# A change to a kernel

A Trainium2 kernel in raw Bass. Each change is traced through the code before it is run; then its result is given, and at the end why.

## The inputs

From the reference program:

~~~python
D_MODEL = 1024
BATCH = 1
SEQ = 256
DEPTH = 2
N_EVEN = (DEPTH + 1) // 2
N_ODD = DEPTH // 2
GLA_HEADS = 4
GLA_DK = 64
GLA_DV = 128
GLA_GATE_RANK = 16
GLA_GATE_TAU = 16.0
GLA_CHUNK = 64
DSA_HEADS = 4
DSA_HEAD_DIM = 128
IDX_HEADS = 8
IDX_DIM = 64
DSA_TOPK = 256
POOL_WINDOWS = (2, 4, 8, 16)
POOL_GROUPS = 4
POOL_CH = 128
SB_HEADS = 4
SB_HEAD_DIM = 128
BLOCK_Q = 128
ROPE_THETA = 10000.0
NORM_EPS = 1e-6
D_FF = ((8 * D_MODEL + 3 * 256 - 1) // (3 * 256)) * 256
AB_SPLITS = (GLA_HEADS * GLA_DK, GLA_HEADS * GLA_DK, GLA_HEADS * GLA_DV, GLA_GATE_RANK,
             GLA_HEADS * GLA_DV,
             DSA_HEADS * DSA_HEAD_DIM, DSA_HEADS * DSA_HEAD_DIM, DSA_HEADS * DSA_HEAD_DIM,
             IDX_HEADS * IDX_DIM, IDX_DIM, IDX_HEADS)
AB_IN = sum(AB_SPLITS)
D_MIX_AB = GLA_HEADS * GLA_DV + DSA_HEADS * DSA_HEAD_DIM
CD_SPLITS = (POOL_GROUPS * POOL_CH, SB_HEADS * SB_HEAD_DIM, SB_HEADS * SB_HEAD_DIM,
             SB_HEADS * SB_HEAD_DIM)
def setup_inputs(seed=0):
    out = dict(first_inputs(seed))
    for name, value in second_inputs(seed + 1).items():
        if name != "x":
            out[name + "_2"] = value
    return out
def setup_inputs(seed=0):
    import zlib
    import numpy as np
    out = dict(_drawn_inputs(seed))
    spreads = {}
    factors = {'gla_gate_b': 8.0,
     'dsa_q_norm': 5.413,
     'dsa_k_norm': 6.76,
     'sb_q_norm': 5.036,
     'sb_k_norm': 4.875,
     'lambda_q1_2': 6.035,
     'lambda_k1_2': 5.227,
     'lambda_q2_2': 2.91,
     'attn_subln_g_2': 4.968,
     'ffn_norm_g_2': 4.506,
     'final_norm_g_2': 2.716}
    for name, (base, spread) in spreads.items():
        noise = np.random.default_rng([zlib.crc32(name.encode()), seed]).standard_normal(out[name].shape)
        drawn = base * np.exp(spread * noise) if base else spread * noise
        out[name] = __import__('jax').numpy.asarray(drawn.astype(out[name].dtype))
    for name, factor in factors.items():
        out[name] = (out[name] * factor).astype(out[name].dtype)
    return out
~~~

## The kernel

This version passes the check below. Parts that the changes do not touch are left out, as marked.

~~~python
import math
import concourse.bass as bass
from concourse import mybir
from concourse.alu_op_type import AluOpType as ALU
F32 = mybir.dt.float32
F32R = mybir.dt.float32r
I32 = mybir.dt.int32
ACT = mybir.ActivationFunctionType
AX = mybir.AxisListType.X
T = 256
M = 16
L = T + M
# ... lines 13 to 21 left out
E_N = 16
CAP = 2 * L // E_N
# ... lines 24 to 27 left out
NP = 64 + CAP
# ... lines 29 to 32 left out
CONSTS = [
    ("ones", 128), ("eps", 1), ("one", 1), ("inv", 2), ("ident", 128), ("before", 128), ("iota", CAP),
# ... lines 35 to 43 left out
    at, out = 0, {}
# ... lines 45 to 51 left out
CFIRST = COFF["ident"][0]
# ... lines 53 to 84 left out
for _e in range(1, E_N):
# ... lines 86 to 128 left out
        self.t, self.full, self.n, self.taken, self.before, self.done = t, full, n, taken, before, done
    def v(self, *shape):
        a = self.t[:, 0:math.prod(shape)]
        if len(shape) == 1:
            return a
        if len(shape) == 2:
            return a.rearrange("p (a b) -> p a b", b=shape[1])
        return a.rearrange("p (a b c) -> p a b c", b=shape[1], c=shape[2])
class Banks:
    def __init__(self, nc):
        self.t = [nc.alloc_psum_tensor(f"P{i}", [128, 512], F32) for i in range(NBANK)]
        self.full = [nc.alloc_semaphore(f"full{i}") for i in range(NBANK)]
        self.taken = [nc.alloc_semaphore(f"taken{i}") for i in range(NBANK)]
        self.n_full, self.n_taken = [0] * NBANK, [0] * NBANK
        self.turn, self.held, self.uses = 0, {}, {}
    def take(self, key, takers=1, hold=False):
# ... lines 145 to 148 left out
        before = self.n_taken[i]
        self.n_full[i] += 1
        self.n_taken[i] += takers
# ... lines 152 to 163 left out
    def v(self, a, b):
        return self.t[:, 0:a * b].rearrange("p (a b) -> p a b", b=b)
# ... lines 166 to 184 left out
        self.t, self.at = t, 0
# ... lines 186 to 210 left out
class Kit:
# ... lines 212 to 307 left out
    def tokens_of(self, e, c):
        return self.ex.XG[:, e % 2, c, :]
# ... lines 310 to 392 left out
class ExpertViews:
    def __init__(self, s):
# ... lines 395 to 399 left out
        self.OH = s.take(3, E_N * CAP)
# ... lines 401 to 403 left out
        s.at = 2432
        self.EX = [s.take(SLOT, at=s.at), s.take(SLOT, at=s.at + SLOT)]
        o = s.at + 2 * SLOT
        self.OG, self.OGT, self.Y = s.take(3, E_N * 64), s.take(8, L), s.take(2, D)
        assert s.at <= o, s.at
        s.at = o
        self.XF = s.take(2, D, at=s.at)
        self.FT = s.take(3, D)
        self.XG = s.take(2, KC, CAP)
        s.at = 14336
        self.EX.append(s.take(SLOT, at=s.at))
        s.at += SLOT
        odd = s.take(16, CAP)
        hidden = s.take(2, 512)
        self.HT, self.SG = hidden[0:CAP], hidden[64:64 + CAP]
        self.XT = s.take(512)
        self.HD = [s.take(16, CAP), odd]
        self.ss, self.fr = s.take(2, 2), s.take(2, 4)
        assert s.at <= 21440, s.at
def pe_bank(nc, k, key, takers=1, hold=False):
    u = k.banks.take(key, takers, hold)
    if u.before:
        nc.tensor.wait_ge(u.taken, u.before)
    return u
def pe_busy(nc, k, u, n, cols=256):
    for _ in range(n):
        nc.tensor.matmul(u.t[:, 0:cols], k.cc("ones"), k.C[:, 0:cols], start=True, stop=True)
def pe_chunk(nc, k, key, wap, j, h, n, hn=None, busy=0):
    u = pe_bank(nc, k, key)
    pe_busy(nc, k, u, busy)
# ... lines 434 to 436 left out
        ins = nc.tensor.matmul(u.t[:, 0:n], wap[:, c, j * 128:(j + 1) * 128], h[:, c, :], start=c == 0, stop=c == KC - 1)
# ... lines 438 to 442 left out
        ins = nc.tensor.matmul(u.t[0:m, :], h[:, c, r:r + m], wap[:, c, :], start=c == 0, stop=c == KC - 1)
# ... lines 444 to 481 left out
        ins = pe.matmul(u.t[:, 0:n], wl[:, m, :], mh[:, m, :], start=False, stop=m == KC - 1)
# ... lines 483 to 501 left out
def pe_ab(nc, k):
    pe, s, v, P, ring = nc.tensor, k.sem, k.ab, k.banks, k.ring
# ... lines 504 to 506 left out
    def ada(i, busy=4):
        w = ring["ada", 0, i]
        u = pe_bank(nc, k, ("ada", i))
        pe_busy(nc, k, u, busy, 128)
# ... lines 511 to 516 left out
    def ada_turned(n, i, busy=2):
        t = P["ada", i]
        u = pe_bank(nc, k, ("ada_t", i))
        pe_busy(nc, k, u, busy, 128)
# ... lines 521 to 542 left out
    un = pe_bank(nc, k, "narrow", takers=2, hold=True)
# ... lines 544 to 554 left out
    u = pe_bank(nc, k, "gate", takers=2)
# ... lines 556 to 558 left out
        ins = pe.matmul(u.t[:, 256 * i:256 * i + 256], v.G1[0:17, i * 128:(i + 1) * 128], k.GUP[0:17, :], start=True, stop=True)
# ... lines 560 to 571 left out
    for i in range(2):
        ins = pe.transpose(u.v(2, 8)[:, i, :], v.IWR[0:8, i * 128:(i + 1) * 128], k.cc("ident")[0:8, 0:8])
# ... lines 574 to 604 left out
    for i in range(2):
        for p in range(2):
            ins = pe.transpose(u.v(2, 2, 128)[:, i, p, :], KDf[:, p, i * 128:(i + 1) * 128], k.cc("ident"))
# ... lines 608 to 678 left out
        per = 512 // nk
# ... lines 680 to 688 left out
    def turned(i):
        LG = v.LG1 if i else v.LG0
        pe.wait_ge(s["softmax"], 4 if i else 8)
        for j in range(i + 1):
            u = pe_bank(nc, k, ("pt", i, j))
            for hd in range(4):
                ins = pe.transpose(u.v(4, 128)[:, hd, :], LG[:, hd, j * 128:(j + 1) * 128], k.cc("ident"))
# ... lines 696 to 715 left out
    turned(1)
    last_gate(0)
    turned(0)
# ... lines 719 to 742 left out
def pe_ffn(nc, k, layer):
    pe, s, v, P = nc.tensor, k.sem, k.ffn[layer], k.banks
# ... lines 745 to 758 left out
    def gate_up_first():
        uses = [pe_bank(nc, k, ("raw", layer, n), takers=2) for n in range(4)]
# ... lines 761 to 810 left out
    for i in range(1, 11):
        gate_up(i)
        if i == 1:
            bb += [pe_bank(nc, k, ("ffn", layer, j), takers=2, hold=True) for j in range(4)]
        down(i - 1)
    down(10)
def pe_cd(nc, k):
    pe, s, v, P, ring = nc.tensor, k.sem, k.cd, k.banks, k.ring
# ... lines 819 to 825 left out
    def first():
        uses = [pe_bank(nc, k, ("sq", j), takers=2) for j in range(4)]
        P.turn = P.held["ffn", 0, 0]
# ... lines 829 to 884 left out
    after = k.cc("after")
# ... lines 886 to 907 left out
def pe_diff(nc, k):
    pe, s, v, P, ring = nc.tensor, k.sem, k.diff, k.banks, k.ring
# ... lines 910 to 925 left out
        P.turn = P.held["ffn", 1, 0]
# ... lines 927 to 993 left out
    def turn_p(hd):
        P0 = v.PB[hd % 2][0]
        for j, (kr, km) in enumerate(TILES):
            u = pe_bank(nc, k, ("turn", hd, j))
            for i, (r, m) in enumerate(TILES):
                if j == 0:
                    pe.wait_ge(s["asoft"], 12 * hd + 4 * i + 4)
                ins = pe.transpose(u.t[0:km, r:r + m], P0[0:m, i, kr:kr + km], k.cc("ident")[0:m, 0:m])
# ... lines 1002 to 1032 left out
    chunk("cx", 3)
    pv(1)
    attend(3)
    chunk("cc", 0)
    turn_p(2)
    subln(1)
    chunk("cc", 1)
    pv(2)
    chunk("cc", 2)
    turn_p(3)
    subln(2)
    chunk("cc", 3)
    pv(3)
    chunk("cb", 0)
    subln(3)
    for j in range(1, 4):
        chunk("cb", j)
    pe.wait_ge(s["onorm"], 4)
    for j in range(4):
        t = P["cb", j]
        pe.wait_ge(t.taken, t.done)
    pe_out_proj(nc, k, "diff", v.MIX, L)
def pe_experts(nc, k):
    pe, s, v, P, ring = nc.tensor, k.sem, k.ex, k.banks, k.ring
    ident, ones = k.cc("ident"), k.cc("ones")
    u = pe_bank(nc, k, "router")
    pe.wait_ge(s["routed"], 1)
    for c in range(KC):
        t, o = P["diff", "out", c], 32 * (c % 4)
        pe.wait_ge(t.taken, t.done)
        a, n = KC * L + SMALL * c, 2 * SMALL if c < 4 else SMALL
        ins = pe.matmul(u.t[o:o + n, 0:L], k.HWC[:, a:a + n], k.X[:, c, :], start=c < 4, stop=c >= 4)
    ins.then_inc(u.full, 1)
    u = pe_bank(nc, k, ("rms", "ffn2"))
    pe.wait_ge(s["squares"], 6 * OUT_STATS.index("ffn2") + 6)
    for i, (r, m) in enumerate(TILES):
        pe.matmul(u.t[:, i:i + 1], k.HWC[:, r:r + 128], ones[:, 0:1], start=i == 0, stop=False, skip_group_check=True)
    pe.wait_ge(s["square"], SQ["ffn2"] + KC)
    for i, (r, m) in enumerate(TILES):
        ins = pe.matmul(u.t[0:m, i:i + 1], k.H[:, KC - 1, r:r + m], ones[:, 0:1], start=False, stop=True, skip_group_check=True)
    ins.then_inc(u.full, 1)
    u = pe_bank(nc, k, "route")
    t = P["router"]
    pe.wait_ge(t.taken, t.done)
    pe.wait_ge(s["sel"], 1)
    for i, (r, m) in enumerate(TILES):
        ins = pe.matmul(u.v(3, 16)[0:m, i, :], v.LG[:, r:r + m], v.SEL, start=True, stop=True)
    ins.then_inc(u.full, 1)
    def turn_tokens(i):
        r, m = TILES[i]
        for half in range(2):
            u = pe_bank(nc, k, ("tokens", i, half))
            for c in range(4):
                ins = pe.transpose(u.t[0:m, c * 128:(c + 1) * 128], k.X[:, half * 4 + c, r:r + m], ident)
            ins.then_inc(u.full, 1)
    turn_tokens(0)
    turn_tokens(1)
    u = pe_bank(nc, k, "affinity")
    for i, (r, m) in enumerate(TILES):
        pe.wait_ge(s["raff"], 2 * i + 2)
        ins = pe.transpose(u.t[0:16, r:r + m], v.AFF[0:m, i, :], ident[0:m, 0:m])
    ins.then_inc(u.full, 1)
    turn_tokens(2)
    u = pe_bank(nc, k, "picked")
    pe_busy(nc, k, u, 11)
    pe.wait_ge(s["rtop"], 10)
    for i, (r, m) in enumerate(TILES):
        ins = pe.transpose(u.v(3, 16)[0:m, i, :], v.WK[0:16, 6 + r:6 + r + m], ident[0:16, 0:16])
    ins.then_inc(u.full, 1)
    u = pe_bank(nc, k, "rank")
    pe_busy(nc, k, u, 1)
    t = P["picked"]
    pe.wait_ge(t.taken, t.done)
    for i, (r, m) in enumerate(TILES):
        for j in range(i + 1):
            km = TILES[j][1]
            lt = k.cc("before")[0:km, 0:m] if j == i else ones[0:km, 0:m]
            ins = pe.matmul(u.v(3, 16)[0:m, i, :], lt, v.MSK[0:km, j, :], start=j == 0, stop=j == i)
    ins.then_inc(u.full, 1)
    for i in range(3):
# ... lines 1113 to 1138 stand in the diff
            pe.wait_ge(s["og"], i + 1)
            ins = pe.transpose(u.t[0:NP, r:r + m], v.OG[0:m, i, g * 128:g * 128 + NP], ident[0:m, 0:m])
        ins.then_inc(u.full, 1)
    def gate_up(e, i):
        wg, wu = k.weight_at("g", e, i), k.weight_at("u", e, i)
        u = pe_bank(nc, k, ("egu", e, i))
        pe.wait_ge(wg.sem, wg.n)
        pieces = (e, i) == (E_N - 1, 3)
        if not pieces:
            pe.wait_ge(wu.sem, wu.n)
# ... lines 1149 to 1154 stand in the diff
                t = P["turned", e, c // 4]
                pe.wait_ge(t.taken, t.done)
            xs = k.tokens_of(e, c)
            pe.matmul(u.t[0:CAP, :], xs, wg.v(KC, 512)[:, c, :], start=c == 0, stop=c == KC - 1)
            ins = pe.matmul(u.t[64:64 + CAP, :], xs, wu.v(KC, 512)[:, c, :], start=c == 0, stop=c == KC - 1)
            if c + 1 in PIECES.get(("g", e, i), ())[1:-1]:
                ins.then_inc(s["first_used"], 1)
        ins.then_inc(u.full, 1)
        wg.left = wu.left = (u.full, u.n)
    def turn_hidden(e, i):
        u = pe_bank(nc, k, ("eturn", e, i))
        t = P["egu", e, i]
        pe.wait_ge(t.taken, t.done)
        for j in range(4):
            ins = pe.transpose(u.t[:, j * CAP:(j + 1) * CAP], v.HT[:, i % 2, j * 128:(j + 1) * 128], ident[0:CAP, 0:CAP])
        ins.then_inc(u.full, 1)
    def down(e, i, u):
        w = k.weight_at("d", e, i)
        pieces = e == E_N - 1 and i >= 2
        if not pieces:
            pe.wait_ge(w.sem, w.n)
        t = P["eturn", e, i]
        pe.wait_ge(t.taken, t.done)
        for c in range(4):
            if pieces and (i == 3 or c % 2 == 0):
                pe.wait_ge(s[f"last{c // 2 if i == 2 else 2 + c}"], 16)
            hs = v.HD[e % 2][:, 4 * i + c, :]
            first, end = i == 0 and c == 0, i == 3 and c == 3
            pe.matmul(u.t[0:CAP, :], hs, w.v(4, 1024)[:, c, 0:512], start=first, stop=end)
            ins = pe.matmul(u.t[64:64 + CAP, :], hs, w.v(4, 1024)[:, c, 512:1024], start=first, stop=end)
            if e == 0 and c < 3:
                ins.then_inc(s["first_used"], 1)
        if i < 3:
            ins.then_inc(s["edown"], 1)
            w.left = (s["edown"], 3 * e + i + 1)
        else:
            ins.then_inc(u.full, 1)
            w.left = (u.full, u.n)
    def combine(g):
        pe.wait_ge(P["eo", 2 * g + 1].taken, P["eo", 2 * g + 1].done)
        pe.wait_ge(P["back", g].taken, P["back", g].done)
        for c in range(KC):
            u = pe_bank(nc, k, ("comb", g, c))
            pe.matmul(u.t[:, 0:L], v.Y[0:NP, g % 2, c * 128:(c + 1) * 128], v.OGT[0:NP, g, :], start=True, stop=True).then_inc(u.full, 1)
    def turn_residual(i):
        t = P["comb", 6, KC - 1]
        pe.wait_ge(t.taken, t.done)
        for half in range(2):
            u = pe_bank(nc, k, ("fin", i, half), hold=True)
            for c in range(4):
                pe.matmul(u.t[:, c * 128:(c + 1) * 128], k.X[:, 4 * half + c, M + 128 * i:M + 128 * i + 128], ident,
                          start=c == 0, stop=False, skip_group_check=True)
    def combine_last():
        t = P["eo", E_N - 1]
        pe.wait_ge(t.taken, t.done)
        pe.wait_ge(P["back", 7].taken, P["back", 7].done)
        for i in range(2):
            for half in range(2):
# ... lines 1213 to 1220 stand in the diff
            back_map(e - 1)
        if e in COMBINE_AT:
            combine(COMBINE_AT[e])
        for i in range(1, 4):
            if e == E_N - 1 and i < 3:
                turn_residual(i - 1)
            gate_up(e, i)
            turn_hidden(e, i - 1)
        u = pe_bank(nc, k, ("eo", e), takers=2, hold=True)
# ... lines 1230 to 1240 stand in the diff
    pe_ab(nc, k)
    pe_ffn(nc, k, 0)
    pe_cd(nc, k)
    pe_ffn(nc, k, 1)
    pe_diff(nc, k)
    pe_experts(nc, k)
def act_table(nc, n):
    nc.scalar.add_instruction(mybir.InstLoadActFuncSet(
        name=nc.get_next_instruction_name(), engine=mybir.EngineType.Activation, act_func_set_id=n, ins=[], outs=[]))
def act_out(nc, u, dst, src, f=ACT.Copy, **kw):
    nc.scalar.wait_ge(u.full, u.n)
    nc.scalar.activation(dst, src, f, **kw).then_inc(u.taken, 1)
def act_rms(nc, k, name, ps, n, a):
    i, s, u = RMS_AT[name], k.sem, k.banks["rms", name]
    nc.scalar.wait_ge(u.full, u.n)
    nc.scalar.activation(a, ps, ACT.Ln, bias=k.cc("eps"), scale=1.0 / n).then_inc(s["ln"], 1)
    nc.scalar.wait_ge(s["ln"], 2 * i + 1)
    nc.scalar.activation(a, a, ACT.Exp, scale=-0.5).then_inc(s["ln"], 1)
def act_stat(nc, k, name, c0):
    act_rms(nc, k, name, k.banks["rms", name].t[:, 0:L - c0], D, k.RS[:, 2, 0:L - c0])
def act_head_square(nc, k, name, m):
    i, h, s, u, a = RMS_AT[name], HEADS.index(name), k.sem, k.banks["rms", name], m[3]
    nc.scalar.wait_ge(u.full, u.n)
    nc.scalar.activation(a, u.t[:, :], ACT.Ln, bias=k.cc("eps"), scale=1.0 / 128).then_inc(s["ln"], 1)
    nc.scalar.activation(m[2], u.t[:, :], ACT.Identity, bias=k.cc("eps"), scale=1.0 / 128).then_inc(u.taken, 1)
    nc.scalar.wait_ge(s["ln"], 2 * i + 1)
    nc.scalar.activation(a, a, ACT.Exp, scale=-0.5).then_inc(s["ln"], 1)
    nc.scalar.wait_ge(s["ln"], 2 * i + 2)
    nc.scalar.activation(m[1], a, ACT.Square).then_inc(s["lnsq"], 1)
def act_head(nc, k, name, m):
    act_rms(nc, k, name, k.banks["rms", name].t[:, :], 128, m[3])
def act_square(nc, k, c0, c, u=None, n=None):
    if u is not None:
        nc.scalar.wait_ge(u.taken, u.done if n is None else n)
    nc.scalar.activation(k.H[:, c, c0:L], k.X[:, c, c0:L], ACT.Square).then_inc(k.sem["square"], 1)
def act_swap(nc, k, dst, src, rows):
    for z in range(0, 128, 2 * rows):
        nc.scalar.activation(dst[z:z + rows], src[z + rows:z + 2 * rows], ACT.Copy).then_inc(k.sem["swap"], 1)
        nc.scalar.activation(dst[z + rows:z + 2 * rows], src[z:z + rows], ACT.Copy).then_inc(k.sem["swap"], 1)
def act_shift(nc, k, name, layer):
    nc.scalar.wait_ge(k.sem["sa"], sa_done(layer, 0))
    for c in range(KC):
        nc.scalar.wait_ge(k.sem["hs"], HS[name] + c + 1)
        h = k.H[:, c, M:L]
        nc.scalar.activation(h, h, ACT.Identity, bias=k.shift(layer, 0)[:, c:c + 1]).then_inc(k.sem["hn"], 1)
def act_ab(nc, k, high):
    act, s, v, P = nc.scalar, k.sem, k.ab, k.banks
    act_table(nc, SET_SILU)
    act.wait_ge(s["cols_in"], 16)
    act.wait_ge(s["czeros"], 1)
    act.activation(k.C32[:, :, 0:1], k.C8.rearrange("p (a b) -> p a b", b=1), ACT.Silu).then_inc(s["cols"], 1)
    act_table(nc, SET_EXP)
    act.wait_ge(s["x"], 16)
    for c in range(KC):
        act_square(nc, k, M, c)
    act_stat(nc, k, "mix0", M)
    for c in range(KC):
        if c % 4 == 0:
            act.wait_ge(s["sa"], 1 + c // 4)
            u = P["ada_t", c // 4]
            act.wait_ge(u.taken, u.done)
        act.wait_ge(s["xr"], c + 1)
        h = k.H[:, c, M:L]
        act.activation(h, h, ACT.Identity, bias=k.shift(0, 0)[:, c:c + 1], scale=k.SA[:, 0, c:c + 1]).then_inc(s["hn"], 1)
    u = P["narrow"]
    act.wait_ge(s["g1one"], 1)
    act_out(nc, u, v.G1[0:16, :], u.t[0:16, 0:T])
    act_out(nc, u, v.IWR[0:8, :], u.t[32:40, 0:T], scale=(8.0 ** -0.5) * (64.0 ** -0.5))
    act_out(nc, P["ik"], v.IK[:, 0, :], P["ik"].t[:, 0:T])
    u = P["gate"]
    act_out(nc, u, v.GT, u.t[:, :], ACT.Abs)
    act.wait_ge(u.taken, u.done - 1)
    act.activation(v.GT, v.GT, ACT.Exp, scale=-1.0).then_inc(s["gate_a"], 1)
    act.wait_ge(s["gate_a"], 1)
    act.activation(v.GT, v.GT, ACT.Ln, bias=k.cc("one")).then_inc(s["gate_a"], 1)
    act_table(nc, SET_SIN)
    act.wait_ge(s["angle"], 10)
    act.activation(flat(v.SIN), v.AN, ACT.Sin).then_inc(s["trig"], 1)
    act.wait_ge(s["angle"], 12)
    act.activation(flat(v.COS), v.AK, ACT.Sin).then_inc(s["trig"], 1)
# ... lines 1321 to 1324 left out
    def chunk(name, j, dst, scale=1.0):
        act_out(nc, P[name, j], dst, P[name, j].t[:, 0:T], scale=scale)
    chunk("iq", 0, v.IQ[:, 0, :])
    act_out(nc, P["iw"], v.IW, P["iw"].v(2, 8))
# ... lines 1329 to 1335 left out
    act_out(nc, u, v.BT.rearrange("p a b -> p (a b)"), u.t[:, :])
# ... lines 1337 to 1351 left out
    for i in range(2):
        act_out(nc, P["gv", i], v.V[:, i, :], P["gv", i].t[:, :])
    act_out(nc, P["kdt"], v.TR[:, 1, :], P["kdt"].t[:, :])
    def relu(i, grp):
# ... lines 1356 to 1358 left out
        for par in range(2):
            u = P["score", i, grp, par]
            act_out(nc, u, v.RL[:, par * 2:par * 2 + 2, 0:nk], u.v(2, nk), ACT.Relu)
# ... lines 1362 to 1370 left out
    for par in range(2):
        act_out(nc, P["gla_o", par], OTv[:, :, par, :], P["gla_o", par].v(2, T))
# ... lines 1373 to 1393 left out
    act_out(nc, P["dv", 0], v.VA[:, 0, :], P["dv", 0].t[:, :])
    for z in range(2):
        act_head_square(nc, k, f"dk{z}", v.norms[z])
    act_out(nc, P["dv", 1], v.VA[:, 1, :], P["dv", 1].t[:, :])
# ... lines 1398 to 1413 left out
    def turned(i):
        for j in range(i + 1):
            o = 8 * (1 - i) + 4 * j
            act_out(nc, P["pt", i, j], v.PT[:, o:o + 4, :], P["pt", i, j].v(4, 128))
    act_head(nc, k, "go0", v.gated[0])
    turned(1)
    act_head(nc, k, "go1", v.gated[1])
    turned(0)
    chunk("gr", 2, v.RL[:, 2, :])
    for i in (1, 0):
        act_out(nc, P["av", i], v.MIX[:, 4:8, i * 128:(i + 1) * 128], P["av", i].v(4, 128))
# ... lines 1425 to 1501 left out
    act, s, v, P = nc.scalar, k.sem, k.ffn[layer], k.banks
# ... lines 1503 to 1548 left out
    act, s, v, P = nc.scalar, k.sem, k.cd, k.banks
# ... lines 1550 to 1557 left out
    act, s, v, P = nc.scalar, k.sem, k.diff, k.banks
# ... lines 1559 to 1567 left out
def act_cd(nc, k, high):
    act, s, v, P = nc.scalar, k.sem, k.cd, k.banks
    act_stat(nc, k, "mix1", M)
    act_shift(nc, k, "mix1", 1)
    def chunk(name, j, dst):
        act_out(nc, P[name, j], dst, P[name, j].t[:, 0:T])
# ... lines 1574 to 1634 left out
    act_out(nc, P["sv", 0], v.V[:, 0, :], P["sv", 0].t[:, :])
# ... lines 1636 to 1639 left out
    act_out(nc, P["sv", 1], v.V[:, 1, :], P["sv", 1].t[:, :])
    for g in range(4):
        act_out(nc, P["pooled", g], v.MIX[:, g, :], P["pooled", g].t[:, 0:T], scale=k.vv("pool_scale", g, g + 1))
    for hd in range(4):
        act_out(nc, P["values", hd], v.MIX[:, 4 + hd, :], P["values", hd].t[:, 0:T])
# ... lines 1645 to 1653 left out
def act_diff(nc, k, split):
    act, s, v, P = nc.scalar, k.sem, k.diff, k.banks
    act_stat(nc, k, "mix2", 0)
    act_out(nc, P["lam"], v.LM[:, 2:4], P["lam"].t[:, 0:2], ACT.Exp)
    def chunk(name, j, dst):
        act_out(nc, P[name, j], dst, P[name, j].t[:, 0:L])
    def rows(i):
        r, m = TILES[i]
        act_out(nc, P["v2", i], v.V[0:m, i, :], P["v2", i].t[0:m, :], scale=v.RT[0:m, i:i + 1])
# ... lines 1663 to 1672 left out
    def turn_p(hd):
# ... lines 1674 to 1676 left out
        for j, (kr, km) in enumerate(TILES):
            act_out(nc, P["turn", hd, j], v.AT[0:km, hd % 2, j, :], P["turn", hd, j].t[0:km, 0:L])
    def pv(hd):
        u = P["pv", hd]
        act_out(nc, u, v.OT[:, hd, :], u.t[:, 0:L])
# ... lines 1682 to 1686 left out
        act_rms(nc, k, f"sl{hd}", P["rms", f"sl{hd}"].t[:, 0:L], 128, v.bufs[hd % 2][:, 3, 0:L])
    for j in range(4):
        chunk("q2", j, v.Q[:, j, :])
        split.upto(NSPLIT + j + 1)
    for j in range(4):
        chunk("k2", j, v.K[:, j, :])
        split.upto(NSPLIT + j + 5)
    u = P["rt"]
    act.wait_ge(u.full, u.n)
    act.activation(v.RT[:, 0:2], u.t[:, 0:2], ACT.Copy).then_inc(s["rooted_t"], 1)
    act.activation(v.RT[0:16, 2:3], u.t[0:16, 2:3], ACT.Copy).then_inc(u.taken, 1)
    act.wait_ge(s["rooted_t"], 1)
    act.wait_ge(u.taken, u.done)
    rows(0)
    attend(0)
    rows(1)
    rows(2)
    split.upto(16)
    attend(1)
    split.upto(17)
    chunk("cx", 0, v.CX[:, 0, :])
    split.upto(18)
    turn_p(0)
    chunk("cx", 1, v.CX[:, 1, :])
    split.upto(19)
    act.wait_ge(s["drope"], 7)
    pv(0)
    split.upto(20)
    attend(2)
    chunk("cx", 2, v.CX[:, 2, :])
    split.upto(21)
    turn_p(1)
    subln(0)
    chunk("cx", 3, v.CX[:, 3, :])
    split.upto(22)
    act.wait_ge(s["drope"], 8)
    pv(1)
    attend(3)
    turn_p(2)
    split.upto(23)
    subln(1)
    pv(2)
    split.upto(24)
    turn_p(3)
    subln(2)
    pv(3)
    subln(3)
    act.wait_ge(*k.split_left[18])
    act_out_high(nc, k, "diff", 0)
    for c in range(3):
        act.wait_ge(s["onorm"], c + 1)
        act_mix_high(nc, k, "diff", v.MIX, c)
    act.wait_ge(*k.split_left[22])
    act_out_high(nc, k, "diff", 1)
    act.wait_ge(s["onorm"], 4)
    act_mix_high(nc, k, "diff", v.MIX, 3)
    for j in range(4):
        u = P["cb", j]
        act.wait_ge(u.taken, u.done)
        act_mix_high(nc, k, "diff", v.MIX, 4 + j)
    act.wait_ge(*k.split_left[23])
    act_out_high(nc, k, "diff", 2)
    for c in range(KC):
        act_out_next(nc, k, "diff", c)
        act_square(nc, k, 0, c, P["diff", "out", c])
def act_experts(nc, k):
    act, s, v, P = nc.scalar, k.sem, k.ex, k.banks
    act_out(nc, P["router"], v.LG, P["router"].t[:, 0:L])
    act_rms(nc, k, "ffn2", P["rms", "ffn2"].t[:, 0:3], D, v.RQ[:, 2, :])
    u, roots = P["route"], v.RQ[:, 0, :]
    act.wait_ge(u.full, u.n)
    act.wait_ge(s["rscaled"], 1)
    for i, (r, m) in enumerate(TILES):
        act.activation(v.AFF[0:m, i, :], u.v(3, 16)[0:m, i, :], ACT.Exp, bias=v.mx[0:m, i:i + 1], scale=roots[0:m, i:i + 1],
                       accum_out=v.sm[0:m, i:i + 1]).then_inc(s["rexp"] if i < 2 else u.taken, 1)
    def turn_tokens(i):
        m = TILES[i][1]
        for half in range(2):
            act_out(nc, P["tokens", i, half], v.FT[0:m, i, half * 512:half * 512 + 512], P["tokens", i, half].t[0:m, :],
                    scale=roots[0:m, i:i + 1])
# ... lines 1767 to 1774 stand in the diff
        if 4 * e + i >= 2:
            t = P["egu", e, i - 2] if i >= 2 else P["egu", e - 1, i + 2]
            act.wait_ge(t.taken, t.done)
        act.activation(v.SG[:, i % 2, :], u.t[0:CAP, :], ACT.Silu).then_inc(s["esilu"], 1)
    act_table(nc, SET_SILU)
    pick(0)
    for e in range(E_N):
        gate(e, 0)
        if 1 <= e <= 8:
            act_out(nc, P["back", e - 1], v.OGT[0:NP, e - 1, :], P["back", e - 1].t[0:NP, 0:L])
        for i in range(1, 4):
            gate(e, i)
        if e < E_N - 1:
            t = P["turned", e, 1]
            act.wait_ge(t.full, t.n)
            pick(e + 1)
        else:
            act_table(nc, SET_EXP)
        u, g, r = P["eo", e], e // 2, 64 * (e % 2)
        act.wait_ge(u.full, u.n)
        if e == 0:
            act.wait_ge(s["yzero"], 1)
        if g >= 2:
            t = P["comb", g - 2, KC - 1]
            act.wait_ge(t.full, t.n)
        act.activation(v.Y[r:r + CAP, g % 2, 0:512], u.t[0:CAP, :], ACT.Copy).then_inc(u.taken, 1)
    def squares(i, half):
        u, n = P["fin", i, half], 2 * i + half
        act.wait_ge(u.full, u.n)
        act.activation(k.HWC[:, 512 * n:512 * n + 512], u.t[:, :], ACT.Square, accum_out=v.ss[:, i, half:half + 1]).then_inc(u.taken, 1)
    def root(i):
        a = v.fr[:, i, 1:2]
        act.wait_ge(s["fin_rs"], 5 * i + 1)
        act.activation(a, v.fr[:, i, 0:1], ACT.Ln, bias=k.cc("eps"), scale=1.0 / D).then_inc(s["fin_root"], 1)
        act.wait_ge(s["fin_root"], 2 * i + 1)
        act.activation(a, a, ACT.Exp, scale=-0.5).then_inc(s["fin_root"], 1)
    def final(i):
        x = v.XF[:, i, 512:1024]
        act.wait_ge(s["weighed"], 2 * i + 2)
        act.wait_ge(s["fin_rs"], 5 * i + 5)
        act.activation(x, x, ACT.Identity, scale=v.fr[:, i, 3:4]).then_inc(s["final_a"], 1)
    squares(0, 0)
    squares(0, 1)
    squares(1, 0)
    root(0)
    squares(1, 1)
    root(1)
    final(0)
    final(1)
def scalar_program(nc, k):
    high, split = [ActHigh(nc, k, layer) for layer in range(2)], ActSplit(nc, k)
    act_ab(nc, k, high[0])
    act_ffn(nc, k, 0, high[0], split)
    act_cd(nc, k, high[1])
    act_ffn(nc, k, 1, high[1], split)
    act_diff(nc, k, split)
    act_experts(nc, k)
def dve_rms_begin(nc, k, name, ps, n, r, v, a):
    i, s, u = RMS_AT[name], k.sem, k.banks["rms", name]
    nc.vector.wait_ge(s["ln"], 2 * i + 1)
    nc.vector.tensor_scalar(v, ps, 1.0 / n, EPS, ALU.mult, ALU.add).then_inc(u.taken, 1)
    nc.vector.wait_ge(s["ln"], 2 * i + 2)
    nc.vector.tensor_tensor(r, a, a, ALU.mult).then_inc(s["rs"], 1)
def dve_rms_end(nc, k, name, r, v, a):
    i, s, u = RMS_AT[name], k.sem, k.banks["rms", name]
    nc.vector.wait_ge(u.taken, u.done)
    nc.vector.wait_ge(s["rs"], rms_done(name) - 2)
    nc.vector.scalar_tensor_tensor(out=v, in0=v, scalar=-0.5, in1=r, op0=ALU.mult, op1=ALU.mult).then_inc(s["rs"], 1)
    nc.vector.wait_ge(s["rs"], rms_done(name) - 1)
    nc.vector.scalar_tensor_tensor(out=r, in0=v, scalar=1.5, in1=a, op0=ALU.add, op1=ALU.mult).then_inc(s["rs"], 1)
def dve_rms(nc, k, name, ps, n, r, v, a):
    dve_rms_begin(nc, k, name, ps, n, r, v, a)
    dve_rms_end(nc, k, name, r, v, a)
def rms_done(name):
    n = RMS_AT[name] + 1
    return 3 * n - sum(x in HEADS for x in RMS[:n])
def dve_stat(nc, k, name, c0):
    n = L - c0
    dve_rms(nc, k, name, k.banks["rms", name].t[:, 0:n], D, k.RS[:, 0, 0:n], k.RS[:, 1, 0:n], k.RS[:, 2, 0:n])
def dve_heads(nc, k, name, bufs, src, weight):
    def begin(z):
        m, n = bufs[z], f"{name}{z}"
        dve_rms_begin(nc, k, n, k.banks["rms", n].t[:, :], 128, m[1], m[2], m[3])
    def end(z):
        m, n, x = bufs[z], f"{name}{z}", src[:, 512 * z:512 * z + 512]
        dve_rms_end(nc, k, n, m[1], m[2], m[3])
        nc.vector.wait_ge(k.sem["rs"], rms_done(n))
        nc.vector.scalar_tensor_tensor(out=x, in0=x, scalar=weight, in1=m[1], op0=ALU.mult, op1=ALU.mult).then_inc(k.sem["norm"], 1)
    begin(0)
    end(0)
    begin(1)
    end(1)
def dve_heads_refine(nc, k, name, bufs, src, weight, *half):
    s, dve = k.sem, nc.vector
    for z in half:
        n, x = f"{name}{z}", src[:, 512 * z:512 * z + 512]
        u, r, v, a = k.banks["rms", n], bufs[z][1], bufs[z][2], bufs[z][3]
        dve.wait_ge(u.taken, u.done)
# ... lines 1873 to 1929 left out
    s, done = k.sem, 6 * OUT_STATS.index(stat)
# ... lines 1931 to 1970 left out
    dve, s, v, P = nc.vector, k.sem, k.ab, k.banks
# ... lines 1972 to 2062 left out
    at = [0]
# ... lines 2064 to 2126 left out
        per = 512 // nk
# ... lines 2128 to 2184 left out
    dve, s, v, P = nc.vector, k.sem, k.ffn[layer], k.banks
# ... lines 2186 to 2250 left out
    dve, s, v, P = nc.vector, k.sem, k.cd, k.banks
# ... lines 2252 to 2327 left out
def dve_diff(nc, k, split):
    dve, s, v, P = nc.vector, k.sem, k.diff, k.banks
# ... lines 2330 to 2425 left out
    rope("q2", v.Q, 1, 2)
    split.upto(9)
    rope("q2", v.Q, 2, 3)
    rope("q2", v.Q, 3, 4)
    split.upto(11)
    rope("k2", v.K, 0, 5)
    split.upto(12)
    rope("k2", v.K, 1, 6)
    split.upto(13)
    rope("k2", v.K, 2, 7)
    rope("k2", v.K, 3, 8)
    split.upto(14)
    attend(0)
    attend(1)
    split.upto(16)
    attend(2)
    split.upto(18)
    subln(0)
    split.upto(19)
    attend(3)
    gated(0)
    split.upto(20)
    subln(1)
    gated(1)
    split.upto(22)
    convolve(0)
    gated(2)
    split.upto(23)
    convolve(1)
    subln(2)
    gated(3)
    split.upto(24)
    convolve(2)
    convolve(3)
    convolved(0)
    subln(3)
    for j in range(1, 4):
        convolved(j)
    groups = k.cc("ident").rearrange("p (g e) -> p e g", e=32)[:, 0:16, :]
    dve.tensor_reduce(k.ex.SEL, groups, AX, ALU.add).then_inc(s["sel"], 1)
    dve_mix_low(nc, k, "diff", v.MIX, *range(KC))
    dve_out_low(nc, k, "diff", 0)
    dve_out_proj(nc, k, "diff", L, 0, None, "ffn2")
def dve_experts(nc, k):
    dve, s, v, P = nc.vector, k.sem, k.ex, k.banks
    u, t, roots = P["route"], P["rms", "ffn2"], v.RQ[:, 0, :]
    dve_rms_begin(nc, k, "ffn2", t.t[:, 0:3], D, roots, v.RQ[:, 1, :], v.RQ[:, 2, :])
    dve.wait_ge(u.full, u.n)
    dve.wait_ge(s["wkzero"], 2)
    for a, b, m in ((0, 2, 128), (2, 3, TILES[2][1])):
        dve.tensor_reduce(v.mx[0:m, a:b], u.v(3, 16)[0:m, a:b, :], AX, ALU.max, negate=True).then_inc(s["rmax"], 1)
    dve_rms_end(nc, k, "ffn2", roots, v.RQ[:, 1, :], v.RQ[:, 2, :])
    dve.wait_ge(s["rs"], rms_done("ffn2"))
    dve.wait_ge(s["rmax"], 2)
    dve.tensor_tensor(v.mx, v.mx, roots, ALU.mult).then_inc(s["rscaled"], 1)
    for i, (r, m) in enumerate(TILES):
        if i < 2:
            dve.wait_ge(s["rexp"], i + 1)
        else:
            dve.wait_ge(u.taken, u.done)
        dve.reciprocal(v.sm[0:m, i:i + 1], v.sm[0:m, i:i + 1]).then_inc(s["raff"], 1)
        dve.wait_ge(s["raff"], 2 * i + 1)
        dve.tensor_scalar(v.AFF[0:m, i, :], v.AFF[0:m, i, :], v.sm[0:m, i:i + 1], None, ALU.mult).then_inc(s["raff"], 1)
    u = P["affinity"]
    dve.wait_ge(u.full, u.n)
    dve.tensor_copy(v.WK[0:16, 6:6 + L], u.t[0:16, 0:L]).then_inc(u.taken, 1)
    dve.wait_ge(u.taken, u.done)
    for n in range(5):
        if n:
            dve.wait_ge(s["rtop"], 2 * n)
        dve.max(v.m8[0:16, :], v.WK[0:16, :]).then_inc(s["rtop"], 1)
        dve.wait_ge(s["rtop"], 2 * n + 1)
        dve.match_replace(v.WK[0:16, :], v.m8[0:16, :], v.WK[0:16, :], -1.0).then_inc(s["rtop"], 1)
    u = P["picked"]
    dve.wait_ge(u.full, u.n)
    for i, (r, m) in enumerate(TILES):
        dve.tensor_scalar(v.MSK[0:m, i, :], u.v(3, 16)[0:m, i, :], 0.0, None, ALU.is_lt).then_inc(s["rmask"] if i < 2 else u.taken, 1)
    t, u = u, P["rank"]
    dve.wait_ge(u.full, u.n)
    dve.wait_ge(t.taken, t.done)
# ... lines 2506 to 2521 stand in the diff
                                         op0=ALU.add, op1=ALU.mult).then_inc(s["rank"] if i < 2 else u.taken, 1)
                if i < 2:
                    dve.wait_ge(s["rank"], i + 1)
                else:
                    dve.wait_ge(u.taken, u.done)
            o = v.OH[0:m, i, a * CAP:b * CAP].rearrange("p (e s) -> p e s", s=CAP)
# ... lines 2528 to 2536 stand in the diff
        if n >= 2:
            t = P["eturn", e, i - 2] if i >= 2 else P["eturn", e - 1, i + 2]
            dve.wait_ge(t.full, t.n)
        dve.tensor_tensor(v.HT[:, i % 2, :], u.t[64:64 + CAP, :], v.SG[:, i % 2, :], ALU.mult).then_inc(u.taken, 1)
    def turned(e, i):
        u = P["eturn", e, i]
        dve.wait_ge(u.full, u.n)
        if e >= 2 and i == 0:
            t = P["eo", e - 2]
            dve.wait_ge(t.full, t.n)
        dve.tensor_copy(v.HD[e % 2][:, 4 * i:4 * i + 4, :], u.v(4, CAP)).then_inc(u.taken, 1)
    def combine(g):
        for c in range(KC):
            u = P["comb", g, c]
            dve.wait_ge(u.full, u.n)
            if c == 0:
                t = P["diff", "out", KC - 1] if g == 0 else P["comb", g - 1, KC - 1]
                dve.wait_ge(t.taken, t.done)
            dve_residual(nc, k, u, u.t[:, 0:L], c, 0, None)
    for e in range(E_N):
        hidden(e, 0)
        if e in COMBINE_AT:
            combine(COMBINE_AT[e])
        for i in range(1, 4):
            hidden(e, i)
            turned(e, i - 1)
        turned(e, 3)
        if e < E_N - 1:
            pick(e + 1)
            gather_picks(e + 1)
        u, g, r = P["eo", e], e // 2, 64 * (e % 2)
        dve.wait_ge(u.full, u.n)
        if e == 0:
            dve.wait_ge(s["yzero"], 1)
        if g >= 2:
            t = P["comb", g - 2, KC - 1]
            dve.wait_ge(t.full, t.n)
        dve.tensor_copy(v.Y[r:r + CAP, g % 2, 512:1024], u.t[64:64 + CAP, :]).then_inc(u.taken, 1)
    def weighed(i, half):
        u = P["fin", i, half]
        dve.wait_ge(u.taken, u.done)
        dve.tensor_tensor(v.XF[:, i, half * 512:half * 512 + 512], u.t[:, :], k.CB[:, half * 512:half * 512 + 512], ALU.mult).then_inc(s["weighed"], 1)
    def sums(i):
        f, n = v.fr[:, i, :], 5 * i
        for half in range(2):
            u = P["fin", i, half]
            dve.wait_ge(u.taken, u.done)
        dve.tensor_tensor(f[:, 0:1], v.ss[:, i, 0:1], v.ss[:, i, 1:2], ALU.add).then_inc(s["fin_rs"], 1)
        dve.wait_ge(s["fin_rs"], n + 1)
        dve.tensor_scalar(f[:, 2:3], f[:, 0:1], 1.0 / D, EPS, ALU.mult, ALU.add).then_inc(s["fin_rs"], 1)
    def root(i):
        f, n = v.fr[:, i, :], 5 * i
        dve.wait_ge(s["fin_root"], 2 * i + 2)
        dve.tensor_tensor(f[:, 3:4], f[:, 1:2], f[:, 1:2], ALU.mult).then_inc(s["fin_rs"], 1)
        dve.wait_ge(s["fin_rs"], n + 3)
        dve.scalar_tensor_tensor(out=f[:, 2:3], in0=f[:, 2:3], scalar=-0.5, in1=f[:, 3:4], op0=ALU.mult, op1=ALU.mult).then_inc(s["fin_rs"], 1)
        dve.wait_ge(s["fin_rs"], n + 4)
        dve.scalar_tensor_tensor(out=f[:, 3:4], in0=f[:, 2:3], scalar=1.5, in1=f[:, 1:2], op0=ALU.add, op1=ALU.mult).then_inc(s["fin_rs"], 1)
    def final(i):
        x = v.XF[:, i, 0:512]
        dve.wait_ge(s["weighed"], 2 * i + 1)
        dve.wait_ge(s["fin_rs"], 5 * i + 5)
        dve.tensor_scalar(x, x, v.fr[:, i, 3:4], None, ALU.mult).then_inc(s["final_d"], 1)
    dve.wait_ge(s["fin_in"], 16)
    weighed(0, 0)
    sums(0)
    weighed(0, 1)
    weighed(1, 0)
    root(0)
    sums(1)
    final(0)
    weighed(1, 1)
    root(1)
    final(1)
def vector_program(nc, k):
    low, split = [DveLow(nc, k, layer) for layer in range(2)], DveSplit(nc, k)
    dve_ab(nc, k, low[0])
    dve_ffn(nc, k, 0, low[0], split)
    dve_cd(nc, k, low[1])
    dve_ffn(nc, k, 1, low[1], split)
# ... lines 2617 to 2621 left out
    pool, s, v, P = nc.gpsimd, k.sem, k.ab, k.banks
# ... lines 2623 to 2651 left out
    pool, s, v, P = nc.gpsimd, k.sem, k.cd, k.banks
# ... lines 2653 to 2657 left out
    pool, s, v, P = nc.gpsimd, k.sem, k.diff, k.banks
# ... lines 2659 to 2671 left out
def pool_experts(nc, k):
    pool, s, v, P = nc.gpsimd, k.sem, k.ex, k.banks
# ... lines 2674 to 2683 left out
    for i, (r, m) in enumerate(TILES):
        o = v.OH[0:m, i, :].rearrange("p (e s) -> p e s", s=CAP)
        af = v.AFF[0:m, i, :].rearrange("p (e a) -> p e a", a=1).to_broadcast([m, E_N, CAP])
        pool.tensor_tensor(v.OG[0:m, i, :].rearrange("p (e s) -> p e s", s=64)[:, :, 0:CAP], o, af, ALU.mult).then_inc(s["og"], 1)
# ... lines 2688 to 2697 left out
def sync_program(nc, k):
    sp, s, A, P = nc.sync, k.sem, k.A, k.banks
# ... lines 2700 to 2772 left out
    for tiles, left in REFILLS:
# ... lines 2774 to 2787 left out
    for e in range(E_N):
        if e:
            for i in range(4):
                for x in "gu":
                    if (x, e, i) not in PIECES_OF and (x, e, i) != ("u", E_N - 1, 3):
# ... lines 2793 to 2796 left out
        if e == E_N - 1:
# ... lines 2798 to 2802 left out
        for i in range(4):
            if e and (e < E_N - 1 or i < 2) and ("d", e, i) not in PIECES_OF:
                beside_ring("d", e, i)
    for i, n, first in ((2, 2, 0), (3, 4, 2)):
        w = k.ring["d", E_N - 1, i]
        sp.wait_ge(*w.prev.left)
        for c in range(n):
            a, b = SLOT // n * c, SLOT // n * (c + 1)
            sp.dma_start(w.t[:, a:b], A["w_down_2"][E_N - 1, i][:, a:b]).then_inc(s[f"last{first + c}"], 16)
# ... lines 2812 to 2825 left out
def constants(names):
# ... lines 2827 to 2830 left out
    c["ident"] = np.eye(128, dtype=f)
# ... lines 2832 to 2843 left out
    same = (p[:, None] // 64) == (p[None, :] // 64)
# ... lines 2845 to 2863 left out
    c["iota"] = np.broadcast_to(np.arange(1, CAP + 1, dtype=f), (128, CAP))
# ... lines 2865 to 2874 left out
    def columns(a, starts, n=512):
# ... lines 2876 to 2930 left out
~~~

## The check

Each version is built for the chip and then run in the instruction-level simulator with its race detector on. The run must end, and the outputs must be finite and agree with the reference within bounds. A version can fail by a data race, a semaphore race, a deadlock, NaN or inf, wrong values, a read of memory that it has not written, or a refusal by the build. The simulator fills memory that was never written with NaN and refuses most reads of bytes that still belong to an earlier tile. The race detector takes semaphore waits and drains, with what follows from them, as order. Queue order serves between TensorE's matmuls and transposes, except in the row-tile case below; on another engine it does not order a compute instruction's write after an earlier compute instruction's read, whatever the distance. It also counts as data races, when nothing orders them, two engines on one PSUM bank and 32-partition quadrant, reads included; two matmuls from different row tiles of one tiling mode into one bank and quadrant; and two Pool instructions in which different Q7 cores both read or both write the same 16 partitions, the cores being counted from each operand's start partition. A wait on an engine's compute instruction covers its earlier compute instructions. Most reads of SBUF or PSUM bytes last written under another tensor's name are refused, padding included.

## Change 1, to the kernel above

~~~diff
--- before.py
+++ after.py
@@ -1113,26 +1113,26 @@
         for half in range(2):
             t = P["tokens", i, half]
             pe.wait_ge(t.taken, t.done)
-    def pick(e):
-        u = pe_bank(nc, k, ("picks", e), takers=2)
-        if e == 0:
+    def pick(e, half):
+        u = pe_bank(nc, k, ("picks", e, half), takers=2)
+        if (e, half) == (0, 0):
             pe_busy(nc, k, u, 1)
         for i, (r, m) in enumerate(TILES):
             pe.wait_ge(s["onehot"], i + 1 + 3 * min(e, 1))
-            for half in range(2):
-                ins = pe.matmul(u.t[64 * half:64 * half + CAP, :], v.OH[0:m, i, e * CAP:(e + 1) * CAP],
-                                v.FT[0:m, i, half * 512:half * 512 + 512], start=i == 0, stop=i == 2)
+            for q in range(2):
+                o = 512 * half + 256 * q
+                ins = pe.matmul(u.t[64 * q:64 * q + CAP, 0:256], v.OH[0:m, i, e * CAP:(e + 1) * CAP],
+                                v.FT[0:m, i, o:o + 256], start=i == 0, stop=i == 2)
         ins.then_inc(u.full, 1)
-    def turn_picks(e):
-        t = P["picks", e]
-        for half in range(2):
-            u, r = pe_bank(nc, k, ("turned", e, half)), 64 * half
-            if half == 0:
-                pe_busy(nc, k, u, 2 if e == 0 else 0)
-                pe.wait_ge(t.taken, t.done)
-            for c in range(4):
-                ins = pe.transpose(u.v(4, CAP)[:, c, :], v.XT[r:r + CAP, c * 128:(c + 1) * 128], ident[r:r + CAP, r:r + CAP])
-            ins.then_inc(u.full, 1)
+    def turn_picks(e, half):
+        t, u = P["picks", e, half], pe_bank(nc, k, ("turned", e, half))
+        if (e, half) == (0, 0):
+            pe_busy(nc, k, u, 1)
+        pe.wait_ge(t.taken, t.done)
+        for c in range(4):
+            r, o = 64 * (c // 2), 256 * half + 128 * (c % 2)
+            ins = pe.transpose(u.v(4, CAP)[:, c, :], v.XT[r:r + CAP, o:o + 128], ident[r:r + CAP, r:r + CAP])
+        ins.then_inc(u.full, 1)
     def back_map(g):
         u = pe_bank(nc, k, ("back", g))
         for i, (r, m) in enumerate(TILES):
@@ -1149,6 +1149,8 @@
         if (e, i) == (0, 0):
             pe_busy(nc, k, u, 1)
         for c in range(KC):
+            if (e, i) == (0, 0) and c == 1:
+                turn_picks(0, 1)
             if pieces and c % 4 == 0:
                 pe.wait_ge(s[f"lastu{c // 4}"], 16)
             if i == 0 and c % 4 == 0:
@@ -1213,8 +1215,9 @@
                 u = P["fin", i, half]
                 pe.matmul(u.t[:, :], v.OGT[0:NP, 7, M + 128 * i:M + 128 * i + 128], v.Y[0:NP, 1, half * 512:half * 512 + 512],
                           start=False, stop=True, skip_group_check=True).then_inc(u.full, 1)
-    pick(0)
-    turn_picks(0)
+    pick(0, 0)
+    pick(0, 1)
+    turn_picks(0, 0)
     for e in range(E_N):
         gate_up(e, 0)
         if 1 <= e <= 8:
@@ -1230,11 +1233,13 @@
         down(e, 0, u)
         turn_hidden(e, 3)
         if e < E_N - 1:
-            pick(e + 1)
+            pick(e + 1, 0)
+            pick(e + 1, 1)
         for i in range(1, 4):
             down(e, i, u)
             if i == 2 and e < E_N - 1:
-                turn_picks(e + 1)
+                turn_picks(e + 1, 0)
+                turn_picks(e + 1, 1)
         P.drop(("eo", e))
     combine_last()
 def tensor_program(nc, k):
@@ -1767,8 +1772,9 @@
     for i in range(3):
         turn_tokens(i)
     def pick(e):
-        u = P["picks", e]
-        act_out(nc, u, v.XT[0:CAP, :], u.t[0:CAP, :])
+        for half in range(2):
+            u = P["picks", e, half]
+            act_out(nc, u, v.XT[0:CAP, 256 * half:256 * half + 256], u.t[0:CAP, 0:256])
     def gate(e, i):
         u = P["egu", e, i]
         act.wait_ge(u.full, u.n)
@@ -2506,16 +2512,19 @@
     def weighed_by(n, part, m):
         return v.GAIN[:, n * part:n * (part + 1)].rearrange("p (a b) -> p a b", b=1).to_broadcast([128, n, m])
     def pick(e):
-        u = P["picks", e]
+        for half in range(2):
+            take_pick(e, half)
+    def take_pick(e, half):
+        u = P["picks", e, half]
         dve.wait_ge(u.full, u.n)
-        dve.tensor_copy(v.XT[64:64 + CAP, :], u.t[64:64 + CAP, :]).then_inc(u.taken, 1)
+        dve.tensor_copy(v.XT[64:64 + CAP, 256 * half:256 * half + 256], u.t[64:64 + CAP, 0:256]).then_inc(u.taken, 1)
     def gather_picks(e):
         for half in range(2):
             u = P["turned", e, half]
             dve.wait_ge(u.full, u.n)
             dve.tensor_tensor(v.XG[:, e % 2, 4 * half:4 * half + 4, :], u.v(4, CAP), weighed_by(4, half, CAP),
                               ALU.mult).then_inc(u.taken, 1)
-    for a, b in ((0, 1), (1, E_N)):
+    def one_hot(a, b):
         for i, (r, m) in enumerate(TILES):
             if a == 0:
                 dve.scalar_tensor_tensor(out=v.SV[0:m, i, :], in0=u.v(3, 16)[0:m, i, :], scalar=1.0, in1=v.MSK[0:m, i, :],
@@ -2528,9 +2537,11 @@
             io = k.cc("iota")[0:m, :].rearrange("p (a s) -> p a s", a=1).to_broadcast([m, b - a, CAP])
             sv = v.SV[0:m, i, a:b].rearrange("p (e a) -> p e a", a=1).to_broadcast([m, b - a, CAP])
             dve.tensor_tensor(o, io, sv, ALU.is_equal).then_inc(s["onehot"], 1)
+    one_hot(0, 1)
     pick(0)
     dve.wait_ge(s["routed"], 2)
     gather_picks(0)
+    one_hot(1, E_N)
     def hidden(e, i):
         u, n = P["egu", e, i], 4 * e + i
         dve.wait_ge(s["esilu"], n + 1)
~~~

### Trace

1. The hunks, in order.
- PE `pick(e, half)`: one bank per half, key `("picks", e, half)`, `takers=2`. Outputs go to partitions `64*q : 64*q+CAP`, columns 0:256, from `FT` columns `512*half + 256*q`.
- PE `turn_picks(e, half)`: bank `("turned", e, half)`. The row start is now `r = 64*(c//2)` and the `XT` column is `256*half + 128*(c%2)`. `u.full` is incremented once, after c = 3.
- `gate_up(0, 0)`: `turn_picks(0, 1)` is issued at c == 1, inside the accumulation.
- Prologue: `pick(0,0)`, `pick(0,1)`, `turn_picks(0,0)`.
- Expert loop: two picks and two turns per expert.
- ACT `pick`: two copies of `u.t[0:CAP, 0:256]` into `XT[0:CAP, 256*half:+256]`.
- DVE `pick`/`take_pick`: the same on partitions 64:64+CAP. The loop over `(a, b)` becomes `one_hot(a, b)`.
- DVE order: `one_hot(0,1)`, `pick(0)`, `gather_picks(0)`, then `one_hot(1, E_N)`. Semaphores touched: `onehot`, `rank`, the banks' `full`/`taken`.

2. Sizes. L = 256 + 16 = 272, CAP = 2·272 // 16 = 34. From the uses of `TILES`, its tiles have m = 128, 128, 16. A `turned` bank view `u.v(4, 34)` is columns 0:136 on all 128 partitions.

3. Does the data land where `XG` expects it? For half h and q, the pick output holds features 512h + 256q .. +256 at partitions 64q. ACT copies q = 0 to `XT[0:34, 256h:256h+256]`, and DVE copies q = 1 to `XT[64:98, 256h:256h+256]`. In `turn_picks` for h = 0:
- c = 0 reads r = 0, o = 0: features 0:128.
- c = 1 reads r = 0, o = 128: features 128:256.
- c = 2 reads r = 64, o = 0: features 256:384.
- c = 3 reads r = 64, o = 128: features 384:512.

For h = 1, c = 3 gives r = 64, o = 384, which is features 512 + 256 + 128 = 896:1024, chunk 7. `gather_picks` writes `XG[:, e % 2, 4*half:4*half+4, :]`, so chunk 4h + c matches. The values would be right.

4. Do the two groups in a picks bank clear each other's bits? q = 0 writes partitions 0:34, quadrants 0 and 1. q = 1 writes 64:98, quadrants 2 and 3. The Trainium skill, PSUM — Partial Sum Buffer, states that a first matmul clears the bits only on the quadrants it writes, so the groups are independent. Both q matmuls read operands starting at partition 0 (`OH[0:m]`, `FT[0:m]`), so they share a row position. The readers are ACT on 0:34 and DVE on 64:98, disjoint quadrants, each behind `wait_ge(u.full, u.n)`. No conflict arises here.

5. Do the four transposes of one `turned` bank use one row tile? The line is `pe.transpose(u.v(4, CAP)[:, c, :], v.XT[r:r + CAP, o:o + 128], ident[r:r + CAP, r:r + CAP])`. The Trainium skill, TensorE: Matmul & The Clock Gate, states that a transpose is a matmul and that the row tile position follows the start partition of the SBUF operands. Before the change r was `64 * half`, constant within a bank: bank `("turned", e, 0)` took only row 0 and bank `("turned", e, 1)` only row 64. Now, in `turn_picks(0, 0)`:
- c = 0, 1: operands at partitions 0:34, row tile at 0, output columns 0:34 and 34:68, partitions 0:128.
- c = 2, 3: operands at partitions 64:98, row tile at 64, output columns 68:102 and 102:136, partitions 0:128.

All four have a contraction of 34 rows and 128 output partitions, so they share one tiling mode, and all write the same bank on all four quadrants. Between c = 1 and c = 2 the loop has no wait and no drain; the only wait, `pe.wait_ge(t.taken, t.done)`, stands before c = 0, and the only increment is `ins.then_inc(u.full, 1)` after c = 3. The Trainium skill, PSUM — Partial Sum Buffer, states that different row tiles cannot access one bank at the same time, that disjoint columns do not help, and that software has to synchronise them. The check exempts row tiles from queue order and counts this pair as a data race. The race is present on every schedule, first at c = 2 of `turn_picks(0, 0)`, and again for each of the 32 turns up to `turn_picks(15, 1)`.

6. Is anything met earlier? Before that point the new code runs `pick(0,0)` and `pick(0,1)`. Their waits are `onehot` ≥ 1, 2, 3, met by the three increments of `one_hot(0, 1)`. Inside `one_hot`, `u` is looked up when called: at `one_hot(0, 1)` it is still `P["rank"]`, since `take_pick` and `gather_picks` bind their own local `u`. `one_hot(1, E_N)` skips the `a == 0` block and does not use `u`. `OH[:, i, 0:34]` is written before its read, and `FT` is covered by the unchanged waits on `P["tokens", i, half]`. The prologue picks run clean.

7. Can the moved `one_hot(1, E_N)` deadlock? It now follows `gather_picks(0)`, which waits for `("turned", 0, 1)` to be full. PE issues that turn at c == 1 of `gate_up(0, 0)`. At c = 0 PE waits on `P["turned", 0, 0].taken`, given by DVE in the first half of `gather_picks(0)`, after `pick(0)`, which needs only the two picks banks. `turn_picks(0, 1)` needs ACT's and DVE's copies of half 1, both issued earlier on their queues. At c = 4 PE waits on `("turned", 0, 1).taken`, which DVE then gives. PE's wait for `onehot` ≥ 4..6 comes only at `pick(1, 0)`. Pool's reads of all of `OH` depend on waits in lines left out. The bank rotation in `take` is left out too, so the `u.before` wait of the turn taken inside the open `egu` group cannot be traced. The printed lines close no cycle.

8. Are the `XT` overwrites for expert e + 1 ordered after the reads of expert e? ACT waits `t = P["turned", e, 1]`, `act.wait_ge(t.full, t.n)`, whose increment sits on the last transpose of both halves, and a wait on a PE compute instruction covers its earlier compute instructions. DVE's copies wait on the `full` of `("picks", e+1, half)`, incremented by PE matmuls issued after those turns. For e = 0 the turn of half 1 is in `gate_up(0, 0)`, before `pick(1, 0)`. Both writers are ordered.

9. Legality and space. Operands stay fp32 and in the same memories, outputs are 256 columns within one bank, and no SBUF buffer grows. Each key is taken on PE before the engines that look it up, `("turned", 0, 1)` at c = 1 ahead of its lookup at c = 4.

10. Weighing. The layout, the counts and the buffer reuse hold, and the untraced bank rotation is at most a possible fault that would come later. The one certain fault is in `turn_picks`: transposes from row tile 0 and row tile 64 write one bank on the same quadrants with nothing but queue order between them. The forecast is a data race, a PSUM bank conflict, reported at the third transpose of `turn_picks(0, 0)`.

Verdict before the run: it fails with a data race (chance of passing: 6 in 100).

### Result

The version failed with a data race.

~~~text
PsumBankConflict: PSUM bank conflict (core 0): PE WRITE(P3) and the earlier PE WRITE(P3) both use PSUM bank 3, partitions 0-31, and nothing orders them: the earlier instruction is PE instruction #5026 and engine PE is only synchronized with PE instructions through #5017. PSUM collision: two Tensor Engine matmuls from different row tiles (stationary operands at SBUF partitions 0 and 64, tiling mode 64x128) write the same PSUM bank quadrant (partitions 0-127 and 0-127) without ordering. The PE array runs different row tiles of one tiling mode concurrently; on trn2 this is NRT error 1004 (PSUM_COLLISION) at 4 or more fp32 columns per matmul and silently wrong sums at 1-2 columns.
Prior Instruction I-5888 :  PE Matmult out=[dt.float32@P3_set+34:[[512, 128], [1, 34]]] in=[dt.float32@C_set+132:[[1446, 34], [1, 34]], dt.float32@SCR5_set+20128:[[21440, 34], [1, 128]]] start_tensor_calc=True stop_tensor_calc=True is_transpose=True tile_size=(64, 128) tile_position=(0, 0) 
Current Instruction I-5889 :  PE Matmult out=[dt.float32@P3_set+68:[[512, 128], [1, 34]]] in=[dt.float32@C_set+92740:[[1446, 34], [1, 34]], dt.float32@SCR5_set+1392160:[[21440, 34], [1, 128]]] start_tensor_calc=True stop_tensor_calc=True is_transpose=True tile_size=(64, 128) tile_position=(64, 0) 
~~~

## Trying a fix

Step 5 found it: I-5888 is c = 1 at row 0, I-5889 is c = 2 at row 64, both in P3. `r = 64 * (c // 2)` set it off. One repair is to order c = 2 after c = 1; a third count on the picks bank's `taken` does.

~~~diff
--- before.py
+++ after.py
@@ -1115,5 +1115,5 @@
             pe.wait_ge(t.taken, t.done)
     def pick(e, half):
-        u = pe_bank(nc, k, ("picks", e, half), takers=2)
+        u = pe_bank(nc, k, ("picks", e, half), takers=3)
         if (e, half) == (0, 0):
             pe_busy(nc, k, u, 1)
@@ -1129,8 +1129,11 @@
         if (e, half) == (0, 0):
             pe_busy(nc, k, u, 1)
-        pe.wait_ge(t.taken, t.done)
+        pe.wait_ge(t.taken, t.done - 1)
         for c in range(4):
             r, o = 64 * (c // 2), 256 * half + 128 * (c % 2)
             ins = pe.transpose(u.v(4, CAP)[:, c, :], v.XT[r:r + CAP, o:o + 128], ident[r:r + CAP, r:r + CAP])
+            if c == 1:
+                ins.then_inc(t.taken, 1)
+                pe.wait_ge(t.taken, t.done)
         ins.then_inc(u.full, 1)
     def back_map(g):
~~~

PE waits for both copies, runs row 0, adds the third count and waits for it before row 64, so every turn is ordered. The third increment follows the two that the first wait counted, so it does not race. A reuse of a picks bank before its turn would deadlock; at most two other takes lie between, so that is unlikely. The left-out rotation in `take`, and faults hidden behind the first, remain the risk. Chance of passing: 86 in 100.

The patched version passed the check.

The pass confirms that one wait between c = 1 and c = 2 removes the conflict, and that holding each picks bank until its third count causes no deadlock here. This cures the fault, though the patched version was not run on a chip. It gives up any overlap between the two row tiles of a turn. That `done` follows `takers=3` rests on left-out lines. With the turn's own take counted, three takes come before the third count of `("picks", 0, 1)`: `("turned", 0, 0)`, `("egu", 0, 0)` and `("turned", 0, 1)`. No other printed place needs the same mending.

## Why change 1 failed

The rule comes from the Trainium skill, PSUM — Partial Sum Buffer: different row tiles of one tiling mode may not write one bank and quadrant unsynchronised, whatever the columns. The original kernel was protected by `r = 64 * half`, one row tile per bank. A chip would be harmed: at 34 fp32 columns, above the threshold of 4, that page gives error 1004.

The trace in hindsight. The forecast of the trace was right, and step 5 decided it. The sizes in step 2 (m = 128, 128, 16) were inferred from uses of `TILES`, whose definition is left out. Step 7 left the bank rotation in `take` and Pool's waits untraced. The failing run stopped before settling them. The patched version takes the same keys in the same order and ran to its end, so they bring neither a deadlock nor a race there, even with the third count on each picks bank. The message does not name the expert; the pair is likely in `turn_picks(0, 0)`, as step 10 said. The trace named no second fault, and none showed.

To carry over. When a change regroups matmuls or transposes into PSUM banks, list the SBUF start partition of each instruction's operands per bank; writes from two row positions of one tiling mode to the same bank and quadrant need separate banks, or a wait or drain between them, since TensorE queue order does not cover them.
